# A change to a kernel

A Trainium2 kernel in Tile. Each change is traced through the code before it is run; then its result is given, and at the end why.

## The inputs

From the reference program:

~~~python
D_MODEL = 1024
BATCH = 1
SEQ = 1024
DEPTH = 2
EXPAND = 2
D_INNER = EXPAND * D_MODEL
N_HEADS = 8
HEAD_QK = D_MODEL // N_HEADS
HEAD_V = D_INNER // N_HEADS
QK_W = N_HEADS * HEAD_QK
CONV_K = 4
CHUNK = 64
NORM_EPS = 1e-6
N_MIXERS = 2
N_GDN = (DEPTH + 1) // 2
N_MLSTM = DEPTH // 2
GDN_IN = 2 * QK_W + 2 * D_INNER + 2 * N_HEADS
MLSTM_IN = 2 * QK_W + 3 * D_INNER + 2 * N_HEADS
kernel_name = 'hybrid_gdn_mlstm_interleaved'
_drawn_inputs = setup_inputs
def setup_inputs(seed: int = 0) -> dict:
    key = jax.random.key(seed)
    ks = jax.random.split(key, 16)
    nrm = jax.random.normal
    x = nrm(ks[0], (BATCH, SEQ, D_MODEL), jnp.float32)
    norm_w = 1.0 + 0.02 * nrm(ks[1], (DEPTH, D_MODEL), jnp.float32)
    final_norm_w = 1.0 + 0.02 * nrm(ks[2], (D_MODEL,), jnp.float32)
    gdn_w_in = nrm(ks[3], (N_GDN, D_MODEL, GDN_IN), jnp.float32) * D_MODEL ** -0.5
    gdn_conv_w = nrm(ks[4], (N_GDN, CONV_K, 2 * QK_W + D_INNER), jnp.float32) * CONV_K ** -0.5
    gdn_a_log = jnp.log(jax.random.uniform(ks[5], (N_GDN, N_HEADS), jnp.float32, 1.0, 16.0))
    dt = jnp.exp(jax.random.uniform(ks[6], (N_GDN, N_HEADS), jnp.float32, jnp.log(1e-3), jnp.log(1e-1)))
    gdn_dt_bias = dt + jnp.log(-jnp.expm1(-dt))
    gdn_norm_w = 1.0 + 0.02 * nrm(ks[7], (N_GDN, HEAD_V), jnp.float32)
    gdn_w_out = nrm(ks[8], (N_GDN, D_INNER, D_MODEL), jnp.float32) * D_INNER ** -0.5
    mlstm_w_in = nrm(ks[9], (N_MLSTM, D_MODEL, MLSTM_IN), jnp.float32) * D_MODEL ** -0.5
    mlstm_conv_w = nrm(ks[10], (N_MLSTM, CONV_K, 2 * QK_W), jnp.float32) * CONV_K ** -0.5
    mlstm_i_bias = 0.1 * nrm(ks[11], (N_MLSTM, N_HEADS), jnp.float32)
    mlstm_f_bias = jnp.linspace(3.0, 6.0, N_HEADS, dtype=jnp.float32)[None, :] + 0.1 * nrm(ks[12], (N_MLSTM, N_HEADS), jnp.float32)
    mlstm_norm_w = 1.0 + 0.02 * nrm(ks[13], (N_MLSTM, HEAD_V), jnp.float32)
    mlstm_w_out = nrm(ks[14], (N_MLSTM, D_INNER, D_MODEL), jnp.float32) * D_INNER ** -0.5
    return {'x': x, 'norm_w': norm_w, 'final_norm_w': final_norm_w,
            'gdn_w_in': gdn_w_in, 'gdn_conv_w': gdn_conv_w, 'gdn_a_log': gdn_a_log, 'gdn_dt_bias': gdn_dt_bias,
            'gdn_norm_w': gdn_norm_w, 'gdn_w_out': gdn_w_out,
            'mlstm_w_in': mlstm_w_in, 'mlstm_conv_w': mlstm_conv_w, 'mlstm_i_bias': mlstm_i_bias,
            'mlstm_f_bias': mlstm_f_bias, 'mlstm_norm_w': mlstm_norm_w, 'mlstm_w_out': mlstm_w_out}
def setup_inputs(seed=0):
    import zlib
    import numpy as np
    out = dict(_drawn_inputs(seed))
    spreads = {}
    factors = {'final_norm_w': 7.719, 'gdn_norm_w': 5.015, 'mlstm_i_bias': 64.0, 'mlstm_norm_w': 33.368}
    for name, (base, spread) in spreads.items():
        noise = np.random.default_rng([zlib.crc32(name.encode()), seed]).standard_normal(out[name].shape)
        drawn = base * np.exp(spread * noise) if base else spread * noise
        out[name] = __import__('jax').numpy.asarray(drawn.astype(out[name].dtype))
    for name, factor in factors.items():
        out[name] = (out[name] * factor).astype(out[name].dtype)
    return out
~~~

## The kernel

This version passes the check below. Parts that the changes do not touch are left out, as marked.

~~~python
from contextlib import ExitStack, contextmanager, nullcontext
from itertools import chain
import concourse.bass as bass
import concourse.tile as tile
from concourse import mybir
from concourse.masks import make_identity
from concourse._compat import with_exitstack
F32 = mybir.dt.float32
F32R = mybir.dt.float32r
BF16 = mybir.dt.bfloat16
AF = mybir.ActivationFunctionType
ALU = mybir.AluOpType
AX = mybir.AxisListType
PSUM = bass.MemoryType.PSUM
P = 128
T = 1024
D = 1024
NT = T // P
KT = D // P
H = 8
DK = 128
DV = 256
ET = DV // P
QK = H * DK
DI = H * DV
EPS = 1e-6
NEG = -1e30
BLK = 32
NB = P // BLK
NG4 = P // (NB * NT)
HT = 4
NORM0 = (4, 9)
NORM1 = ((-1, 4, 6), (-1, 9, 15))
RAW = 3
QB, AB = 4, 4
WB, GB = 2, 2
OUT0 = "k", "wraw"
VT = "ccpp", "ccbx"
ORDER = "o0 a0 h1 b0 o4 a4 o6 a6 b4 b6"
R8 = range(8)
LOOK = 2
VLO = (((1, 3, 6, 7), (1, 2, 3, 5, 7)), ((3, 6, 7), (1, 3, 5, 7)))
FIRST = {0: "g", 13: "g", 18: "g", 23: "g", 28: "g", 33: "p", 37: "p", 42: "b", 46: "b", 50: "b", 54: "bp", 60: "pr", 68: "s",
         72: "l", 74: "l", 76: "l", 78: "l"}
UNITS = ({u: "ss" for u in range(14, 27, 2)},
         {0: "v", 1: "v", 2: "vt", 3: "vp", 4: "p", 6: "p", 8: "p", 11: "s",
          **{u: "ss" for u in (13, 15, 17, 19, 22, 24, 26)}, 28: "s"})
PF, PM = {0: R8, 4: R8, 6: ()}, {0: (0, 2, 4, 6), 4: (0, 2, 4), 6: (0,)}
LASTENDS = ((4, 4), (6, 8), (8, 8))
KEYS = ((4, 9, 11, 14), (28, 31, 32, 35), (22, 25, 26, 29))
QUERIES = ((17, 20, 22, 30), (68, 71, 76, 76), (82, 82, 86, 91))
SOLVE = (27, 44, 32)
MERGE = ((78, 82), (86, 93), (86, 100))
TOKENS = ((37, 37, 81, 85), (71, 74, 97, 103), (64, 68, 107, 110))
SCAN = (91, 113, 102)
PACE = ((3, 3, 8), (4, 3, 10), (4, 3, 11))
BLOCKS = (101, 115, 114, 132)
XLOADS = (24, 116)
LAST = (156, 158, 157, 159)
TH = HT * P
@with_exitstack
def hybrid_kernel(ctx, tc, x_in, norm_w, final_norm_w, gdn_w_in, gdn_conv_w, gdn_a_log, gdn_dt_bias, gdn_norm_w,
# ... lines 63 to 66 left out
    V, A, G = nc.vector, nc.scalar, nc.gpsimd
    const = ctx.enter_context(tc.tile_pool(name="const", bufs=1))
    big = ctx.enter_context(tc.tile_pool(name="big", bufs=1))
    wp = ctx.enter_context(tc.tile_pool(name="wp", bufs=2))
    hp = ctx.enter_context(tc.tile_pool(name="hp", bufs=2))
    sp = ctx.enter_context(tc.tile_pool(name="sp", bufs=2))
    dp = ctx.enter_context(tc.tile_pool(name="dp", bufs=1, space=bass.MemoryType.DRAM))
    pw = ctx.enter_context(tc.tile_pool(name="pw", bufs=8, space=PSUM))
    banks = {"p": 2, "b": 1, "x": 1, "c": 2, "d": 2}
    def pwork(name, tag="b"):
        return pw.tile([P, 512], F32, tag=tag, bufs=banks[tag], name=name)
    x = [[big.tile([P, TH], F32, tag=f"x{k}_{i}", name=f"x{k}_{i}") for i in range(2)] for k in range(KT)]
    def x_of(k, c0, n):
        half, c = divmod(c0, HT)
        return x[k][half][:, c * P:(c + n) * P]
    def half_of(w, c0, i):
        return w[c0 // P][:, i * KT // 2:(i + 1) * KT // 2, :]
    def load_w(src, name):
        raw = wp.tile(list(src.shape), F32, tag="wraw", bufs=WB, name=f"{name}_raw")
        nc.sync.dma_start(raw, src)
        return raw
    def load_halves(w, c0, name):
        return [load_w(half_of(w, c0, i), f"{name}_{i}") for i in range(2)]
    def load_gates(w, name):
        raw = sp.tile([P, KT, 2 * H], F32, tag="t", bufs=2, name=f"{name}_raw")
        nc.sync.dma_start(raw, w)
        return raw
    def load_q(w, name):
        raw = wp.tile([P, KT, P], F32, tag="raw", bufs=RAW, name=f"{name}_raw")
        nc.sync.dma_start(raw, w[0])
        return raw
    for half in range(2):
# ... lines 99 to 101 left out
        if half == 0:
            nw_rows = sp.tile([2 * KT, P], F32, tag="w", name="nw_rows")
            nc.sync.dma_start(nw_rows, norm_w.rearrange("l (k p) -> (l k) p", p=P))
            wk0 = load_halves(gdn_w_in, QK, "gk0")
            wg0 = load_gates(gdn_w_gates, "ggate")
            wq0 = load_q(gdn_w_in, "gq0")
    ident = const.tile([P, P], F32, name="ident")
    make_identity(nc, ident)
    ones = const.tile([P, P], F32, name="ones")
    G.memset(ones, 1.0)
    tri = sp.tile([P, P], F32, tag="S", name="tri")
    G.affine_select(tri, ones, pattern=[[1, P]], compare_op=ALU.is_ge, fill=0.0, base=0, channel_multiplier=-1)
    tail = sp.tile([P, P], F32, tag="S", name="tail")
    G.affine_select(tail, ones, pattern=[[-1, P]], compare_op=ALU.is_gt, fill=0.0, base=0, channel_multiplier=1)
    cmask = const.tile([P, P], F32, name="cmask")
    G.memset(cmask, 0.0)
    G.affine_select(cmask, cmask, pattern=[[1, P]], compare_op=ALU.is_ge, fill=NEG, base=0, channel_multiplier=-1)
    dmask = const.tile([P, NB], F32, name="dmask")
    G.memset(dmask, 0.0)
    for b in range(NB):
        G.memset(dmask[b * BLK:(b + 1) * BLK, b:b + 1], 1.0)
    mhalf = const.tile([P, 8], F32, name="mhalf")
    G.memset(mhalf, -0.5)
    phalf = const.tile([P, 8], F32, name="phalf")
    G.memset(phalf, 0.5)
    unit = sp.tile([P, BLK // NG4 * BLK], F32, tag="w", name="unit")
# ... lines 128 to 130 left out
    unit_rows = dp.tile([P, BLK // NG4 * BLK], F32, name="unit_rows")
    nc.sync.dma_start(unit_rows, unit)
    def load_rows(name, *srcs):
        rows, n = sp.tile([P, P], F32, tag="w", name=f"{name}_rows"), 0
        for src, m in srcs:
            nc.sync.dma_start(rows[n:n + m], src)
            n += m
        return rows[:n]
    def columns(rows, name):
        n = rows.shape[0]
        ps = pwork(f"{name}_ps", "d")
        nc.tensor.transpose(ps[:, :n], rows, ident[:n, :n])
        cols = const.tile([P, n], F32, name=name)
        V.tensor_copy(cols, ps[:, :n])
        return cols
# ... lines 146 to 151 left out
    alog = const.tile([P, H], F32, name="alog")
    nc.sync.dma_start(alog, gdn_a_log[0].partition_broadcast(P))
    dtb = const.tile([P, H], F32, name="dtb")
    nc.sync.dma_start(dtb, gdn_dt_bias[0].partition_broadcast(P))
    ibias = const.tile([P, H], F32, name="ibias")
    nc.sync.dma_start(ibias, mlstm_i_bias[0].partition_broadcast(P))
    fbias = const.tile([P, H], F32, name="fbias")
# ... lines 159 to 161 left out
    def h_tile(part, k, half, name):
        return big.tile([P, TH], F32R, tag=h_tag(part, k, half), name=name)
    def squares_of(c0, n, name, tag, bufs, pool=()):
        accs = {}
        for k in range(KT):
            e = G if k in pool else V
            sq = hp.tile([P, TH], F32, name=f"{name}_sq{k}", **({"tag": tag, "bufs": bufs} if e in accs else
                         {"tag": "tt" if e is G else "nt", "bufs": 2}))[:, :n * P]
            A.activation(sq, x_of(k, c0, n), AF.Square)
            if e in accs:
                e.tensor_tensor(accs[e], accs[e], sq, ALU.add)
            else:
                accs[e] = sq
        return list(accs.values())
    def sums_of(accs, name, tag="b"):
        n = accs[0].shape[1] // P
        cs = pwork(f"{name}_cs", tag)[:, :len(accs) * n]
        for i, acc in enumerate(accs):
            for c in range(n):
                mm(cs[:, i * n + c:i * n + c + 1], acc[:, c * P:(c + 1) * P], ones[:, :1], start=True, stop=True)
        return [cs[:, i * n:(i + 1) * n] for i in range(len(accs))]
    def rstd_of(sums, name):
        n = sums[0].shape[1]
        rc = sp.tile([P, HT], F32, tag="rc", name=f"{name}_rc")[:, :n]
        V.tensor_scalar(rc, sums[0], 1.0 / D, EPS, ALU.mult, ALU.add)
        for cs in sums[1:]:
            V.scalar_tensor_tensor(rc, cs, 1.0 / D, rc, ALU.mult, ALU.add)
        G.tensor_tensor(rc, rc, mhalf[:, :n], ALU.pow)
        diag = hp.tile([P, HT, P], F32, tag="rowb", bufs=1, name=f"{name}_diag")[:, :n, :]
        V.tensor_tensor(diag, ident.unsqueeze(1).to_broadcast([P, n, P]), rc.unsqueeze(2).to_broadcast([P, n, P]),
                        ALU.mult)
        return diag
    def rows_of(diag, name, tag="b"):
        rs = pwork(f"{name}_rs", tag)[:, :diag.shape[1] * P]
        mm(rs, ones, diag.rearrange("p c t -> p (c t)"), start=True, stop=True)
        return rs
    def prenorm(layer, half, diag, tag="b"):
        rs = rows_of(diag, f"n{layer}_{half}", tag)
        for k in range(KT):
            hn = hp.tile([P, TH], F32, tag=("q", "acc")[layer], bufs=4 - layer, name=f"hn{layer}_{half}_{k}")
            V.scalar_tensor_tensor(hn, x[k][half], nwc[:, layer * KT + k:layer * KT + k + 1], rs, ALU.mult, ALU.mult)
            hi, lo = (h_tile(part, k, half, f"{part}{layer}_{k}_{half}") for part in ("hh", "hl"))
            h_hi[k][half], h_lo[k][half] = hi, lo
            A.copy(hi, hn)
            (V if k in VLO[layer][half] else G).tensor_tensor(lo, hn, hi.bitcast(F32), ALU.subtract)
    def split(raw, name, tiles=None, e=None, scale=None):
        shape = list(raw.shape)
        hi, lo = tiles or (wp.tile(shape, F32R, tag=f"ws_{n}", bufs=3, name=f"{name}_{n}") for n in ("hi", "lo"))
        if scale is None:
            A.copy(hi, raw)
            (e or G).tensor_tensor(lo, raw, hi.bitcast(F32), ALU.subtract)
        else:
            for k in range(shape[1]):
                c = scale[:, k:k + 1]
                A.activation(hi[:, k], raw[:, k], AF.Copy, scale=c)
                V.scalar_tensor_tensor(lo[:, k], raw[:, k], c, hi.bitcast(F32)[:, k], ALU.mult, ALU.subtract)
        return hi, lo
    def split_halves(w, c0, name, raws=None):
        return [split(t, f"{name}_{i}") for i, t in enumerate(raws or load_halves(w, c0, name))]
    def proj_half(parts, name, half, sink):
        ps = pwork(f"{name}_ps{half}", "p")
        for k in range(KT):
            hi, lo = parts[k // 4]
            for i, (w_, h_) in enumerate(((hi, h_hi), (hi, h_lo), (lo, h_hi))):
                mm(ps, w_[:, k % 4, :], h_[k][half], start=k == 0 and i == 0, stop=k == KT - 1 and i == 2)
            if k == KT - 1:
                sink(half, ps)
            yield
    def conv_silu(cw, ntile, tl, dst, name, done=None, after=None):
        col = lambda tap: cw[:, tap * ntile + tl:tap * ntile + tl + 1]
        edge = sp.tile([P, 3], F32, tag="last", bufs=3, name=f"{name}_edge")
# ... lines 233 to 248 left out
    def qk_sink(nm, cw, ntile, h, st, name, after=None):
        st[nm] = []
        def dst(half):
            st[nm].append(hp.tile([P, TH], F32, tag=nm, bufs=QB, name=f"{name}{nm}T{h}_{half}"))
            return st[nm][half]
        return conv_silu(cw, ntile, H + h if nm == "k" else h, dst, f"{name}{nm}{h}", st.setdefault(f"{nm}_done", []),
                         after)
    def first_qk(kparts, qraw, gates, cw, ntile, st, name, between, more=()):
        tiles = [wp.tile([P, KT, P], F32R, tag="raw", bufs=RAW, name=f"{name}q0_{n}") for n in ("hi", "lo")]
# ... lines 258 to 277 left out
    def load_wout():
        j, h = len(wos), H - 1
        raw = hp.tile([P, ET, DV], F32, tag="acc", bufs=3, name=f"wo{j}")
        nc.sync.dma_start(raw, mlstm_w_out[h, j])
        wos.append(split(raw, f"wo{j}", [wp.tile([P, ET, DV], F32R, tag=f"wo_{n}", bufs=4, name=f"wo{j}_{n}")
                                         for n in ("hi", "lo")]))
    def gate_chunk(g, gate, parts, cc, name):
        gp = pwork(f"{name}_gp", "d")
        for e in range(ET):
            nc.tensor.transpose(gp[:, e * P:(e + 1) * P], g[:, e * P:(e + 1) * P], ident)
        s_ = slice(cc * P, (cc + 1) * P)
        g3 = g.rearrange("p (e t) -> p e t", e=ET)
        V.tensor_tensor(g3, gp[:, :DV].rearrange("p (e t) -> p e t", e=ET), gate[:, :, s_], ALU.mult)
        if parts is not None:
            hi, lo = parts
            A.copy(hi[:, :, s_], g3)
            V.tensor_tensor(lo[:, :, s_], g3, hi.bitcast(F32)[:, :, s_], ALU.subtract)
        return g3
    def gated(name, half):
        lo = (wp, "raw", RAW) if half == 0 else (sp, "nd", 1)
        return [pool.tile([P, ET, TH], F32R, tag=tag, bufs=bufs, name=f"{name}_{n}")
                for n, (pool, tag, bufs) in (("hi", (wp, "raw", RAW)), ("lo", lo))]
# ... lines 300 to 313 left out
    def rms_factor(o_ps, extra, name):
        r = sp.tile([P, 1], F32, tag="r", bufs=4, name=f"{name}_r")
        junk = sp.tile([P, DV], BF16, tag="sqr", bufs=1, name=f"{name}_sq")
        A.activation(junk, o_ps[:, :DV], AF.Square, accum_out=r)
        V.scalar_tensor_tensor(r, r, 1.0 / DV, extra, ALU.mult, ALU.add)
        G.tensor_tensor(r, r, mhalf[:, :1], ALU.pow)
        return r
    def log1p_exp_neg_abs(t, name):
        z, s, s2, p = (sp.tile([P, H * NT], F32, tag=t, bufs=n, name=f"{name}_{t}") for t, n in
# ... lines 323 to 336 left out
    slots = []
    def new_blocks():
        blocks.clear()
        for name, k0, half in (("A11", 0, 0), ("A12", 4, 0), ("A21", 0, 1), ("A22", 4, 1)):
            blocks[name] = [(h_hi[k0 + k][half], h_lo[k0 + k][half]) for k in range(4)]
        slots[:] = ([(big, f"x{k}_{i}", 1) for k in range(KT) for i in range(2)]
                    + [(wp, t, 4) for t in ("wo_hi", "wo_lo") * 4])
    def put(name, k, t, e):
        res = []
        for part in ("hh", "hl"):
            pool, tag, bufs = (big, h_tag(part, k, 1), 1) if name == "S4" else slots.pop(0)
            res.append(pool.tile([P, TH], F32R, tag=tag, bufs=bufs, name=f"{name}{part}{k}"))
        A.copy(res[0], t)
        e.tensor_tensor(res[1], t, res[0].bitcast(F32), ALU.subtract)
        blocks.setdefault(name, []).append(res)
    def whole(e, t, parts):
        e.tensor_tensor(t, parts[0].bitcast(F32), parts[1].bitcast(F32), ALU.add)
    def add_parts(e, t, u, parts, op):
        e.tensor_tensor(t, u, parts[0].bitcast(F32), op)
        e.tensor_tensor(t, t, parts[1].bitcast(F32), op)
    def h_blocks(temps, engines):
        e1, e2, e3 = engines
        for k in range(4):
            a, b = temps(k)
            whole(V, a, blocks["A21"][k])
            add_parts(V, b, a, blocks["A22"][k], ALU.add)
            put("S1", k, b, e1)
            add_parts(V, a, a, blocks["A11"][k], ALU.subtract)
            put("S3", k, a, e3)
            add_parts(V, b, b, blocks["A11"][k], ALU.subtract)
            put("S2", k, b, e2)
            yield
    def last_block(temp, e):
        for k in range(4):
            a = temp(k)
            whole(V, a, blocks["A12"][k])
            add_parts(V, a, a, blocks["S2"][k], ALU.subtract)
            put("S4", k, a, e)
            yield
    def product(ps, block, parts, first=True):
        hi, lo = parts
        for k, (bhi, blo) in enumerate(blocks[block]):
            if k:
                yield
            for i, (w_, h_) in enumerate(((hi, bhi), (hi, blo), (lo, bhi))):
                mm(ps, w_[:, k, :], h_, start=first and k == 0 and i == 0, stop=k == 3 and i == 2,
                   skip_group_check=True)
    def load_columns(w, ca, cb, name, spare=False):
        raws = []
        for i in range(2):
            pool, tag, bufs = (hp, "kd1", 1) if spare and i else (wp, "raw", RAW)
            raw = pool.tile([P, 2, KT // 2, P], F32, tag=tag, bufs=bufs, name=f"{name}_raw{i}")
            for j, c0 in enumerate((ca, cb)):
                nc.sync.dma_start(raw[:, j], half_of(w, c0, i))
            raws.append(raw)
        return raws
    class Columns:
        def __init__(self, w, ca, cb, name, sink, sums=False, small=False):
            self.w, self.ca, self.cb, self.name, self.sink = w, ca, cb, name, sink
            self.sums, self.small = sums, small
        def load(self):
            if not self.small:
                self.raws = load_columns(self.w, self.ca, self.cb, self.name)
        def small_operands(self):
            blocks_ = [(c0, i) for c0 in (self.ca, self.cb) for i in range(2)]
            fetch = lambda n: load_w(half_of(self.w, *blocks_[n]), f"{self.name}_{n}")
            raw = fetch(0)
            for n in range(4):
                now, raw = raw, fetch(n + 1) if n < 3 else None
                yield split(now, f"{self.name}_{n}")
        def operands(self):
            if self.small:
                yield from self.small_operands()
                return
            part = lambda n, raw: split(raw, f"{self.name}_{n}")
            for e in range(2):
                top, bottom = (raw[:, e] for raw in self.raws)
                yield part(f"{e}0", top)
                yield part(f"{e}1", bottom)
                if self.sums:
                    V.tensor_tensor(bottom, bottom, top, ALU.subtract)
                    yield part(f"{e}2", bottom)
        def products(self):
            for e, tags in enumerate(("pp", "bx")):
# ... lines 421 to 423 left out
                yield
                yield from product(ps[1], "S1" if self.sums else "A21", top)
                yield
                for half in range(2):
                    if half == 0 or self.sums:
                        bottom = operand()
                    yield from product(ps[half], ("A12", "A22")[half], bottom, False)
                    self.sink(e, half, ps[half])
                    yield
    class Pair:
        spare = False
        def __init__(self, w, ca, cb, name, sink, dst=lambda e, half: None, u2=None, engines=None,
                     in_psum=(True, True), bank="x"):
            self.w, self.ca, self.cb, self.name, self.sink, self.dst = w, ca, cb, name, sink, dst
            self.engines, self.in_psum, self.bank = engines or (V, V), in_psum, bank
            self.u2 = u2 or (wp, "wraw", WB)
        def load(self):
            self.raws = load_columns(self.w, self.ca, self.cb, self.name, self.spare)
# ... lines 442 to 456 left out
        def products(self):
            name, sink, dst, at = self.name, self.sink, self.dst, 0
            pool, tag, bufs = self.u2
            u2 = pool.tile([P, TH], F32, tag=tag, bufs=bufs, name=f"{name}_u2")
            p1 = pwork(f"{name}_ps1", "p")
            yield from product(p1, "A11", operand())
            A.copy(u2, p1)
            yield
            p6 = pwork(f"{name}_ps6", "b")
            yield from product(p6, "S2", operand())
            V.tensor_tensor(u2, u2, p6, ALU.add)
            yield
            yield from product(p1, "A12", operand(), False)
            sink(0, 0, p1)
            yield
            u4 = wp.tile([P, TH], F32, tag="wraw", bufs=WB, name=f"{name}_u4")
            p5 = pwork(f"{name}_ps5", "p")
            yield from product(p5, "S1", operand())
            V.tensor_tensor(u4, u2, p5, ALU.add)
            yield
            p7 = pwork(f"{name}_ps7", self.bank)
            yield from product(p7, "S3", operand())
            c22 = dst(1, 1)
            c22 = u4 if c22 is None else c22
            V.tensor_tensor(c22, u4, p7, ALU.add)
            yield
            yield from product(p5, "S4", operand(), False)
            c12 = dst(1, 0)
            if c12 is None:
                c12 = p5 if self.in_psum[0] else hp.tile([P, TH], F32, tag="acc", bufs=3, name=f"{name}_c12")
            V.tensor_tensor(c12, u2, p5, ALU.add)
            sink(1, 0, c12)
            sink(1, 1, c22)
            yield
            yield from product(p7, "A22", operand(), False)
            c21 = dst(0, 1)
            if c21 is None:
                c21 = p7 if self.in_psum[1] else u2
            V.tensor_tensor(c21, u2, p7, ALU.add)
            sink(0, 1, c21)
            yield
    ready, sources = [], []
    def ahead(n):
        while len(ready) < n and sources:
            op = next(sources[0], None)
            if op is None:
                sources.pop(0)
            else:
                ready.append(op)
    def operand():
        ahead(LOOK + 1)
        return ready.pop(0)
    def sources_of(pairs):
        def of(i):
            if i + 1 < len(pairs):
                pairs[i + 1].load()
            yield from pairs[i].operands()
        return [of(i) for i in range(len(pairs))]
    scanned = {}
    @contextmanager
    def behind():
        with ExitStack() as stack:
            for ins in scanned.values():
                stack.enter_context(tc.issue_after(ins))
            yield
    def g_parts(src, heads, half, places, name, res, after=lambda: None):
        for n, (h, e) in enumerate((h, e) for h in heads for e in range(ET)):
            tag, bufs = (("q", QB), ("acc", 3))[n % 2]
            raw = hp.tile([P, TH], F32, tag=tag, bufs=bufs, name=f"{name}{half}_{h}{e}")
            with tc.issue_after(after().ins) if after() else nullcontext():
                nc.sync.dma_start(raw, src[h, e * P:(e + 1) * P, half * TH:(half + 1) * TH])
            hi, lo = places(n, f"{name}p{half}_{h}{e}")
            with behind():
                A.copy(hi, raw)
                V.tensor_tensor(lo, raw, hi.bitcast(F32), ALU.subtract)
            res[h, e] = hi, lo
            yield
# ... lines 534 to 552 left out
    def out_weights(w, heads, place, name, scale=None):
        pool, tag, bufs = place
        for jj in range(0, KT // 2, 2):
            for h in heads:
                for j in range(2):
                    raw = pool.tile([P, ET, DV], F32, tag=tag, bufs=bufs, name=f"{name}_{jj + j}_{h}_raw")
                    fetched.append(nc.sync.dma_start(raw, w[h, jj + j]))
                    yield split(raw, f"{name}_{jj + j}_{h}", scale=scale)
    def load_x(src, half):
        with tc.issue_after(fetched[-1].ins):
            for k in range(KT):
                x[k][half] = big.tile([P, TH], F32, tag=f"x{k}_{half}", name=f"y{k}_{half}")
                nc.sync.dma_start(x[k][half], src(k, half))
    def run(*gens):
        for gen in gens:
            for _ in gen:
                pass
    def steps_of(*gens):
        for gen in gens:
            yield from gen
    def do(gen, n=1):
        for _ in range(n):
            next(gen, None)
# ... lines 576 to 578 left out
    def gate_columns(raw, name, res):
        n = 2 * H
        wg = sp.tile([P, KT, 2 * n], F32R, tag="t", bufs=2, name=f"{name}_w")
# ... lines 582 to 584 left out
        for half in range(2):
            ps = pwork(f"{name}_ps{half}", "d")
            for k in range(KT):
# ... lines 588 to 590 left out
                if k == KT - 1:
                    row = hp.tile([2 * n, TH], F32, tag="acc", bufs=3, name=f"{name}_row{half}")
# ... lines 593 to 603 left out
    NG = H * NT
    gk = lambda name, tag: sp.tile([P, H * NT], F32, tag=tag, bufs=1, name=name)
    a_t, beta = gk("a_t", "gate0"), gk("beta", "gate1")
    gt = sp.tile([P, 2 * H, NT], F32, tag="td", bufs=1, name="gt")
    def gdn_gates():
        yield from gate_columns(wg0, "ggate", gt)
        V.tensor_tensor(hc(a_t), gt[:, :H, :], dtb.unsqueeze(2).to_broadcast([P, H, NT]), ALU.add)
        A.activation(hc(beta), gt[:, H:, :], AF.Exp, scale=-1.0)
        V.tensor_scalar(beta, beta, 1.0, None, ALU.add)
        V.reciprocal(beta, beta)
        lp = log1p_exp_neg_abs(a_t, "sp")
        V.scalar_tensor_tensor(a_t, a_t, 0.0, lp, ALU.max, ALU.add)
        A.activation(alog, alog, AF.Exp)
        V.scalar_tensor_tensor(hc(a_t), hc(a_t), -1.0, alog.unsqueeze(2).to_broadcast([P, H, NT]), ALU.mult, ALU.mult)
    gcs, nlam, ekd, dec = gk("gcs", "gate2"), gk("nlam", "gate3"), gk("ekd", "gate4"), gk("dec", "gate5")
    g_dram = dp.tile([2, H, T], F32, name="g_dram")
    def gdn_decay():
        cum = pwork("cum", "d")
        mm(cum[:, :NG], tri, a_t, start=True, stop=True)
        mm(cum[:, NG:2 * NG], tail, a_t, start=True, stop=True)
        mm(cum[:, 2 * NG:3 * NG], ones, a_t, start=True, stop=True)
        V.tensor_copy(gcs, cum[:, :NG])
        A.activation(nlam, cum[:, :NG], AF.Exp)
# ... lines 627 to 631 left out
        gr_sb = sp.tile([NG, P], F32, tag="xs", bufs=2, name="gr_sb")
        V.tensor_copy(gr_sb, gr_ps[:NG, :P])
        nc.sync.dma_start(g_dram[0].rearrange("h (c t) -> (h c) t", t=P), gr_sb)
        ge_sb = sp.tile([NG, P], F32, tag="xs", bufs=2, name="ge_sb")
# ... lines 636 to 639 left out
    def gdn_columns(h, st):
        st["vt"], st["v"] = {}, []
        def dst(e):
            def of(half):
                t = st["vt"][e, half] = hp.tile([P, TH], F32, tag="acc", bufs=3, name=f"gvT{h}_{e}_{half}")
                return t
            return of
        vs = [conv_silu(gcw, 32, 2 * H + 2 * h + e, dst(e), f"gv{h}_{e}") for e in range(ET)]
        v0 = 2 * QK + h * DV
        sinks_of = lambda *sinks: lambda e, half, src: sinks[e](half, src)
        if h == 0:
            return [Columns(gdn_w_in, v0, v0 + P, f"gv{h}", sinks_of(*vs), small=True)]
        k = qk_sink("k", gcw, 32, h, st, "g")
        q = qk_sink("q", gcw, 32, h, st, "g")
        first = Columns(gdn_w_in, QK + h * DK, v0, f"gkv{h}", sinks_of(k, vs[0]), sums=h > 1)
        if h == 1:
            return [first, Columns(gdn_w_in, h * DK, v0 + P, f"gvq{h}", sinks_of(q, vs[1]))]
        return [first, Pair(gdn_w_in, h * DK, v0 + P, f"gqv{h}", sinks_of(q, vs[1]), u2=(hp, "rowb", 1), in_psum=(True, False),
                            bank="b")]
    def gdn_z(h, st):
        st["gate"] = [None, None]
        def sink(e, half, src):
            if st["gate"][half] is None:
                st["gate"][half] = hp.tile([P, ET, TH], F32, tag="gate", bufs=GB, name=f"gz{h}_{half}")
            A.activation(st["gate"][half][:, e, :], src, AF.Silu)
        c0 = 2 * QK + DI + h * DV
        if h < 2:
            return Columns(gdn_w_in, c0, c0 + P, f"gzp{h}", sink, small=h == 0)
        return Pair(gdn_w_in, c0, c0 + P, f"gzp{h}", sink, in_psum=(True, False), bank="b")
    def gdn_tokens(h, st):
        for half in range(2):
            v = hp.tile([P, HT, DV], F32, tag="v", bufs=2, name=f"gv{h}_h{half}")
# ... lines 672 to 681 left out
    def squares_t(t, s, nm, h, half):
        tp = pwork(f"tp{nm}{h}_{half}", "d")
        for c in range(HT):
            nc.tensor.transpose(tp[:, c * P:(c + 1) * P], t[:, c * P:(c + 1) * P], ident)
        junk = sp.tile([P, P], BF16, tag="sqr", bufs=1, name=f"sqr{nm}{h}_{half}")
        for c in range(HT):
            A.activation(junk, tp[:, c * P:(c + 1) * P], AF.Square, accum_out=s[:, half * HT + c:half * HT + c + 1])
        return tp
    def decay_row(n, h, half):
        row = hp.tile([P, TH], F32, tag="rowb", bufs=1, name=f"growb{n}{h}_{half}")
        nc.sync.dma_start(row, g_dram[n, h, half * TH:(half + 1) * TH].partition_broadcast(P))
        return row
    def gdn_keys(h, st, halves):
        sk, b, irk, nb = (sp.tile([P, NT], F32, tag=n, name=f"{n}{h}") for n in ("sk", "b", "irk", "nb"))
        nd = sp.tile([P, BLK * BLK], F32, tag="nd", bufs=1, name=f"nd{h}")
        kds = hp.tile([P, 2, HT, P], F32, tag=f"kd{h % 2}", bufs=1, name=f"kd{h}")
        st.update(b=b, irk=irk, kd=[None] * 2, at=[None] * 2, nt=[None] * 2, tt=[None] * 2, nd=nd)
        for half in halves:
# ... lines 700 to 707 left out
            st["at"][half] = at = hp.tile([P, HT, P], F32, tag="at", bufs=AB, name=f"at{h}_{half}")
# ... lines 709 to 720 left out
            for c in range(HT):
                s_ = slice(c * P, (c + 1) * P)
                mm(kk[:, c, :], k[:, s_], k[:, s_], start=True, stop=True)
            st["nt"][half] = nt = hp.tile([P, HT, P], F32, tag="nt", bufs=2, name=f"nt{h}_{half}")
            for c in range(HT):
                V.scalar_tensor_tensor(nt[:, c, :], kk[:, c, :], nb[:, half * HT + c:half * HT + c + 1], at[:, c, :],
                                       ALU.mult, ALU.mult)
            nt_dram = dp.tile([HT, NB, BLK * BLK], F32, tag="nt", bufs=2, name=f"nt_dram{h}_{half}")
# ... lines 729 to 735 left out
    def gdn_queries(h, st):
        sq, eq = (sp.tile([P, NT], F32, tag=n, name=f"{n}{h}") for n in ("sq", "eq"))
        st["eq"] = eq
        for half in range(2):
            hs = slice(half * HT, half * HT + HT)
            q, k, at = st["q"][half], st["k"][half], st["at"][half]
            squares_t(q, sq, "q", h, half)
            V.tensor_scalar(eq[:, hs], sq[:, hs], 1e-6, EPS * DK, ALU.add, ALU.mult)
            dec_b = decay_row(1, h, half)
            yield
            kq = pwork(f"kq{h}_{half}", "d").rearrange("p (c i) -> p c i", c=HT)
            for c in range(HT):
                s_ = slice(c * P, (c + 1) * P)
                mm(kq[:, c, :], k[:, s_], q[:, s_], start=True, stop=True)
            V.tensor_tensor(at, kq, at, ALU.mult)
            G.tensor_tensor(q, q, dec_b, ALU.mult)
            yield
    def gdn_solve(h, st):
        nd = st["nd"].rearrange("p (j i) -> p j i", i=BLK)
        rows = sp.tile([P, BLK // NG4 * BLK], F32, tag="t", bufs=2, name=f"xr{h}")
# ... lines 756 to 761 left out
        for j in range(BLK - 1):
            m, n = j // NG4 + 1, BLK - 1 - j
            pr = sp.tile([P, m, n], F32, tag="td", bufs=1, name=f"pr{h}_{j}")
# ... lines 765 to 769 left out
        st["tb"] = dp.tile([NG4, NT, NB, BLK // NG4, BLK], F32, tag="tb", bufs=2, name=f"tb_dram{h}")
# ... lines 771 to 773 left out
        st["td"] = tds = sp.tile([P, NT, BLK], F32, tag="td", bufs=1, name=f"td{h}")
# ... lines 775 to 777 left out
    def gdn_merge(h, st, half):
        nt, td = st["nt"][half], st["td"][:, half * HT:(half + 1) * HT, :]
        st["tt"][half] = tt = hp.tile([P, HT, P], F32, tag="tt", bufs=2, name=f"tt{h}_{half}")
        t_ = sp.tile([P, HT, 64], F32, tag="t", name=f"t{h}_{half}")
# ... lines 782 to 787 left out
        def level(name, n, products):
            ps = pwork(f"{name}{h}_{half}", "d")[:, :HT * n].rearrange("p (c i) -> p c i", c=HT)
            for c in range(HT):
                for o, l, r in products:
                    mm(ps[o:o + n, c, :], l[:, c, :], r[:, c, :], start=True, stop=True)
            return ps
        xp = level("xp", 32, [(32, nt[:32, :, 32:64], t_[:32, :, :32]), (96, nt[64:96, :, 96:], t_[64:96, :, :32])])
        xs = sp.tile([P, HT, 32], F32, tag="xs", name=f"xs{h}_{half}")
# ... lines 796 to 805 left out
        xs = sp.tile([P, HT, 64], F32, tag="xs", name=f"xls{h}_{half}")
# ... lines 807 to 811 left out
    gg_dram = dp.tile([H, DV, T], F32, name="gg_dram")
    def gdn_scan(h, st):
        S = None
        def gate(c):
            half, cc = divmod(c, HT)
            g3 = gate_chunk(st["v"][half][:, cc, :], st["gate"][half], None, cc, f"go{h}_{c}")
            nc.sync.dma_start(gg_dram[h, :, c * P:(c + 1) * P].rearrange("(e p) t -> p e t", p=P), g3)
        for c in range(NT):
# ... lines 820 to 826 left out
            else:
                ks = pwork(f"ks{h}_{c}", "c")
                mm(ks[:, :DV], k[:, s_], S, start=True, stop=True)
                rr = sp.tile([P, DV], F32, tag="xs", bufs=2, name=f"rr{h}_{c}")
                scanned["V"] = V.scalar_tensor_tensor(rr, ks[:, :DV], col(nlam), v, ALU.mult, ALU.add).ins
                yield
            yp = pwork(f"y{h}_{c}", "c")
            mm(yp[:, :DV], st["tt"][half][:, cc, :], rr, start=True, stop=True)
            w = sp.tile([P, DV], F32, tag="w", name=f"w{h}_{c}")
            scanned["A"] = A.activation(w, yp[:, :DV], AF.Copy, scale=st["b"][:, c:c + 1]).ins
            yield
            Sn = None
            if c < NT - 1:
                spn = pwork(f"sn{h}_{c}", "c")
                mm(spn[:, :DV], st["kd"][half][:, cc, :], w, start=True, stop=True)
                Sn = sp.tile([P, DV], F32, tag="S", name=f"S{h}_{c}")
                if S is None:
# ... lines 844 to 848 left out
            if S is not None:
                mm(op[:, :DV], q[:, s_], S, start=True, stop=False)
            mm(op[:, :DV], st["at"][half][:, cc, :], w, start=S is None, stop=True)
            S = Sn
            r = rms_factor(op, st["eq"][:, c:c + 1], f"g{h}_{c}")
# ... lines 854 to 859 left out
    wo_place = lambda n, name: [wp.tile([P, TH], F32R, tag=t, bufs=4, name=f"{name}_{t}") for t in ("wo_hi", "wo_lo")]
    h_place = lambda k, half, name: [h_tile(part, k, half, f"{name}_{part}") for part in ("hh", "hl")]
    double = {}
    def gg_place(half):
        def of(n, name):
            if half == 0:
                return h_place(n, 0, name) if n < 8 else wo_place(n, name) if n < 12 else h_place(n - 12, 1, name)
            if n < 4:
                return h_place(n + 4, 1, name)
            if n < 8:
                tag = ("gate", "v")[n // 2 - 2]
                if n % 2 == 0:
                    double[tag] = [hp.tile([P, ET, TH], F32R, tag=tag, bufs=2, name=f"{name}_{i}") for i in ("hi", "lo")]
                return [t[:, n % 2, :] for t in double[tag]]
            return h_place(n - 8, 1, name) if n < 10 else wo_place(n, name) if n < 14 else h_place(n - 12, 1, name)
        return of
    with tc.manual_schedule(engines={mybir.EngineType.PE}):
# ... lines 877 to 884 left out
        def second_half(step):
            if step == NORM0[0]:
                diags.append(rstd_of(sums_of(accs[1], "n0_1"), "n0_1"))
            if step == NORM0[1]:
                prenorm(0, 1, diags[0])
                new_blocks()
                sources.extend(sources_of(cols))
            if step in (20, 28):
                ahead((step - 16) // 4)
# ... lines 894 to 897 left out
        def at_steps(steps, gen):
            for step in steps:
                plan.setdefault(step, []).append(gen)
        base, starts = 0, []
        for h in range(H):
            starts.append(base)
            base += (64, 96)[h] if h < 2 else 88
        end = base
        for h, (st, base) in enumerate(zip(sts, starts)):
            i = min(h, 2)
            b, (l, m, p) = SCAN[i] + base, PACE[i]
            scan = [b, b + m]
            for c in range(1, NT):
# ... lines 911 to 913 left out
        at_steps((2,), gdn_decay())
        for h, (st, base) in enumerate(zip(sts, starts)):
            i = min(h, 2)
            off = lambda steps: [base + n for n in steps]
            for half in range(2):
                at_steps(off(range(MERGE[i][half] - 4, MERGE[i][half] + 16, 4)), gdn_merge(h, st, half))
            at_steps(off(KEYS[i]), gdn_keys(h, st, range(2)))
            at_steps(off(QUERIES[i]), gdn_queries(h, st))
            at_steps(off(SOLVE[i] + n // 2 for n in range(BLK + 1)), gdn_solve(h, st))
            at_steps(off(TOKENS[i]), gdn_tokens(h, st))
        temps = lambda k: [wp.tile([P, TH], F32, tag="wraw", bufs=WB, name=f"hs{k}_{i}") for i in range(2)]
        def first_blocks():
            gen = h_blocks(temps, (G, V, G))
            for _ in range(4):
                with tc.issue_after(sts[0]["solved"].ins):
                    next(gen)
                yield
# ... lines 931 to 944 left out
        def x_halves():
            for half in range(2):
                load_x(x_src, half)
                yield
        at_steps([end + n for n in XLOADS], x_halves())
        def late():
            yield from out_heads(0, heads, gs[0], "gout")
            yield from out_heads(0, (H - 1,), gs[0], "gout7")
            yield from out_heads(1, range(H), gs[1], "gout")
    w1 = mlstm_w_in
    norms = [None, None]
    x_dram = dp.tile([KT, 2, P, TH], F32, name="x_dram")
    mg_dram = dp.tile([H - 1, DV, T], F32, name="mg_dram")
    def norm1(half, step):
        if step == NORM1[half][0]:
            norms[half] = squares_of(half * HT, HT, f"n1_{half}", "k", QB)
        if step == NORM1[half][1]:
            norms[half] = rstd_of(sums_of(norms[half], f"n1_{half}", "cb"[half]), f"n1_{half}")
        if step == NORM1[half][2]:
            prenorm(1, half, norms[half], "cb"[half])
            for k in range(KT):
                nc.sync.dma_start(x_dram[k, half], x[k][half])
    def v_parts(h, half, places=(None,) * 4):
        parts = []
        for i, place in enumerate(places):
            raw = wp.tile([P, 2, DV], F32, tag="wraw", bufs=WB, name=f"mv{h}_{half}{i}_raw")
            for e in range(ET):
                nc.sync.dma_start(raw[:, :, e * P:(e + 1) * P], w1[2 * QK // P + h * ET + e][:, 2 * i:2 * i + 2, :])
            if place and place[1] == 1:
                both = hp.tile([P, 2, 2, DV], F32R, tag=place[0], bufs=1, name=f"mv{h}_{half}{i}")
                tiles = [both[:, n] for n in range(2)]
            else:
                tiles = place and [hp.tile([P, 2, DV], F32R, tag=place[0], bufs=place[1], name=f"mv{h}_{half}{i}_{n}")
# ... lines 978 to 980 left out
    def mlstm_v(h, st, half, parts, tags):
        hi = hp.tile([P, HT, DV + 2], F32R, tag="v", bufs=2, name=f"mvhi{h}_{half}")
        G.tensor_copy(hi[:, :, DV:], ones[:, :2 * HT].rearrange("p (c n) -> p c n", n=2))
        if half == 0:
            t = sp.tile([P, HT, DV], F32R, tag="nd", bufs=1, name=f"mvlo{h}_{half}")
            lo = [t[:, c, :] for c in range(HT)]
        else:
            ts = [hp.tile([P, 2, DV], F32R, tag="nt", bufs=2, name=f"mvlo{h}_{half}{n}") for n in range(2)]
# ... lines 989 to 1001 left out
    def keys_pair(h, st):
        sinks = [qk_sink(nm, mcw, 16, h, st, "m") for nm in "kq"]
        return Pair(w1, QK + h * DK, h * DK, f"mkq{h}", lambda e, half, src: sinks[e](half, src))
    def values_pair(h, st):
        cs = st["cs"] = {}
        def sink(e, half, src):
            if (e, half) == (0, 0):
                src_, src = src, hp.tile([P, TH], F32, tag="acc", bufs=3, name=f"mv{h}_c11")
                A.copy(src, src_)
            cs[e, half] = src
        c0 = 2 * QK + h * DV
        return Pair(w1, c0, c0 + P, f"mv{h}", sink, u2=(hp, "at", AB), in_psum=(False, False))
    def value_tokens(h, st):
        for half in range(2):
            hi = hp.tile([P, HT, DV + 2], F32R, tag="v", bufs=2, name=f"mvhi{h}_{half}")
            G.tensor_copy(hi[:, :, DV:], ones[:, :2 * HT].rearrange("p (c n) -> p c n", n=2))
            if half == 0:
                t = sp.tile([P, HT, DV], F32R, tag="nd", bufs=1, name=f"mvlo{h}_{half}")
                los = [t[:, :2], t[:, 2:]]
            else:
                los = [hp.tile([P, 2, DV], F32R, tag="nt", bufs=2, name=f"mvlo{h}_{half}{n}") for n in range(2)]
# ... lines 1023 to 1034 left out
    def head_gates():
# ... lines 1036 to 1044 left out
        igr, lfr, b_r, m_r, mx = (sp.tile([NG, P], F32, tag=t, bufs=n, name=f"row{i}") for i, (t, n) in
# ... lines 1046 to 1054 left out
        er = hp.tile([1, 2 * NG], F32, tag="acc", bufs=3, name="er")
        V.tensor_copy(er, ep[:1, :2 * NG])
        me = sp.tile([1, NG], F32, tag="td", bufs=1, name="me")
# ... lines 1058 to 1065 left out
        mp = sp.tile([NG, 1], F32, tag="mp", bufs=1, name="mp")
# ... lines 1067 to 1079 left out
        V.tensor_copy(alpha, tp[:, :NG])
        st["gates"] = V.tensor_scalar(wkey, tp[:, NG:2 * NG], DK ** -0.5, None, ALU.mult)
        A.activation(em, tp[:, 2 * NG:3 * NG], AF.Square, scale=EPS ** 0.5)
        yield
    m_dram = dp.tile([2, NG, P], F32, name="m_dram")
    mrow = m_dram.rearrange("n (h c) t -> n h (c t)", c=NT)
    alpha, wkey, em = gk("alpha", "gate2"), gk("wkey", "gate3"), gk("em", "gate4")
    def gate_sinks(h, st):
        def gate(half):
            st.setdefault("gate", [None, None])
            if st["gate"][half] is None:
                st["gate"][half] = hp.tile([P, ET, TH], F32, tag="gate", bufs=GB, name=f"mg{h}_{half}")
            return st["gate"][half]
        def o_sink(e, half, src):
            A.activation(gate(half)[:, e, :], src, AF.Sigmoid)
        def z_sink(e, half, src):
            sz = src
            if h == 0:
                sz = hp.tile([P, TH], F32, tag="acc", bufs=3, name=f"msz{h}_{e}_{half}")
            A.activation(sz, src, AF.Silu)
            g = gate(half)[:, e, :]
            V.scalar_tensor_tensor(g, g, mnw[:, e:e + 1], sz, ALU.mult, ALU.mult)
        return o_sink, z_sink, lambda e, half: gate(half)[:, e, :]
    def gate_pairs(h, st):
        o_sink, z_sink, place = gate_sinks(h, st)
        c0 = 2 * QK + DI + h * DV
        return [Pair(w1, c0, c0 + P, f"mog{h}", o_sink, place), Pair(w1, c0 + DI, c0 + DI + P, f"mz{h}", z_sink)]
    def first_gates(st):
        o_sink, z_sink, _ = gate_sinks(0, st)
        for nm, c0, sink in (("mog", 2 * QK + DI, o_sink), ("mz", 2 * QK + 2 * DI, z_sink)):
            for e in range(ET):
                parts = split_halves(w1, c0 + e * P, f"{nm}0_{e}")
                for half in (1, 0):
                    yield from proj_half(parts, f"{nm}0_{e}", half, lambda half, ps: sink(e, half, ps))
    def parts_of(t, hi, lo, name, e=G):
        hi, lo = (hp.tile(list(t.shape), F32R, tag=tag, bufs=bufs, name=f"{name}_{n}") for (tag, bufs), n in ((hi, "hi"), (lo, "lo")))
        A.copy(hi, t)
        e.tensor_tensor(lo, t, hi.bitcast(F32), ALU.subtract)
        return hi, lo
    def mlstm_prepare(h, st):
        st.update(kd=[], at=[], int=[])
        ats = []
        for half in range(2):
# ... lines 1123 to 1125 left out
            rho_b = hp.tile([P, HT, P], F32, tag="rowb", bufs=1, name=f"rhob{h}_{half}")
            nc.sync.dma_start(rho_b.rearrange("p c t -> p (c t)"), mrow[0, h, hs].partition_broadcast(P))
            at = hp.tile([P, HT, P], F32, tag="acc", bufs=3, name=f"mat{h}_{half}")
# ... lines 1129 to 1136 left out
            lo = hp.tile([P, HT, P], F32R, tag="tt", bufs=2, name=f"mkd{h}_{half}_lo")
# ... lines 1138 to 1143 left out
        for half, at in enumerate(ats):
# ... lines 1145 to 1147 left out
            for c in range(HT):
                s_ = slice(c * P, (c + 1) * P)
                mm(gp_[:, c, :], k[:, s_], q[:, s_], start=True, stop=True)
            V.scalar_tensor_tensor(at, gp_, DK ** -0.5, at, ALU.mult, ALU.mult)
            st["at"].append(parts_of(at, ("at", AB), ("k", QB), f"mat{h}_{half}"))
            int_b = hp.tile([P, TH], F32, tag="acc", bufs=3, name=f"intb{h}_{half}")
            nc.sync.dma_start(int_b, mrow[1, h, hs].partition_broadcast(P))
            V.tensor_tensor(q, q, int_b, ALU.mult)
            ends = sp.tile([P, HT], F32, tag="ends", bufs=4, name=f"ends{h}_{half}")
# ... lines 1157 to 1159 left out
    def finish(c0, c1):
# ... lines 1161 to 1166 left out
        rs_sb = hp.tile([P, TH], F32, tag="q", bufs=QB, name=f"f{c0}_rs_sb")[:, :n * P]
# ... lines 1168 to 1175 left out
    def mlstm_scan(h, st):
        S = None
        st["g"] = []
        def gate(c, g):
            half, cc = divmod(c, HT)
            g3 = gate_chunk(g, st["gate"][half], st["g"][half], cc, f"mo{h}_{c}")
            if h < H - 1:
                nc.sync.dma_start(mg_dram[h, :, c * P:(c + 1) * P].rearrange("(e p) t -> p e t", p=P), g3)
        for c in range(NT):
# ... lines 1185 to 1190 left out
            def add(ps, w, fresh):
                hi, lo = (t[:, cc, :] for t in w[half])
                mm(ps[:, :DV + 2], hi, vhi, start=fresh, stop=False)
                mm(ps[:, :DV], hi, vlo, start=False, stop=False)
                mm(ps[:, :DV + 2], lo, vhi, start=False, stop=True)
            if c < NT - 1:
                spn = pwork(f"msn{h}_{c}", "c")
                add(spn, st["kd"], True)
                Sn = sp.tile([P, DV + 2], F32, tag="S", name=f"mS{h}_{c}")
# ... lines 1200 to 1208 left out
            S = Sn
            den = sp.tile([P, 1], F32, tag="den", bufs=4, name=f"den{h}_{c}")
# ... lines 1211 to 1213 left out
            g = sp.tile([P, DV], F32, tag="xs", bufs=2, name=f"mo{h}_{c}_g")
# ... lines 1215 to 1224 left out
    def mg_place(half):
        def of(n, name):
            k = (half * (H - 1) * ET + n) % (2 * KT)
            return h_place(k % KT, k // KT, name)
        return of
    loads = [g_parts(mg_dram, heads, half, mg_place(half), "lg", gss[half], lambda half=half: fetched[-10] if half else None)
             for half in range(2)]
    with tc.manual_schedule(engines={mybir.EngineType.PE}):
        k_parts = []
        def first_weights():
            k_parts.append(load_halves(w1, QK, "mk0"))
            for i, raw in enumerate(k_parts[0]):
                yield split(raw, f"mk0_{i}")
# ... lines 1238 to 1248 left out
        mkd = hp.tile([P, 2, HT, P], F32R, tag="kd0", bufs=1, name="mkd")
        st = {"v": []}
        mt_ = sp.tile([P, 2 * H, NT], F32, tag="td", bufs=1, name="mt")
# ... lines 1252 to 1255 left out
        temps = lambda k: [t for t in [wp.tile([P, 2, TH], F32, tag="raw", bufs=RAW, name=f"hs{k}")] for t in (t[:, 0], t[:, 1])]
        hb = h_blocks(temps, (V, V, V))
        lb = last_block(lambda k: hp.tile([P, TH], F32, tag="rowb", bufs=1, name=f"hc{k}"), V)
# ... lines 1259 to 1315 left out
_INS = ['x', 'norm_w', 'final_norm_w', 'gdn_w_in', 'gdn_conv_w', 'gdn_a_log', 'gdn_dt_bias', 'gdn_norm_w', 'gdn_w_out',
        'mlstm_w_in', 'mlstm_conv_w', 'mlstm_i_bias', 'mlstm_f_bias', 'mlstm_norm_w', 'mlstm_w_out', 'gdn_w_gates',
        'mlstm_w_gates']
_OUTS = [((D, T), 'float32')]
def channels_first(t):
    import numpy as _np
    return _np.ascontiguousarray(_np.asarray(t)[0].T)
# ... lines 1323 to 1337 left out
def kernel(**inputs):
# ... lines 1339 to 1343 left out
    for name in _INS:
        a = laid_out(name, inputs)
        arrays[f"in_{name}_dram"] = a
        args.append(nc.dram_tensor(f"in_{name}_dram", a.shape, mybir.dt.from_np(a.dtype), kind="ExternalInput").ap())
    for i, (shape, dtype) in enumerate(_OUTS):
        dt = mybir.dt.from_np(_np.dtype(dtype))
        args.append(nc.dram_tensor(f"out_{i}_dram", shape, dt, kind="ExternalOutput").ap())
# ... lines 1351 to 1355 left out
~~~

## The check

Each version is built for the chip and then run in the instruction-level simulator with its race detector on. The run must end, and the outputs must be finite and agree with the reference within bounds. A version can fail by a data race, a semaphore race, a deadlock, NaN or inf, wrong values, a read of memory that it has not written, or a refusal by the build. The simulator fills memory that was never written with NaN and refuses most reads of bytes that still belong to an earlier tile. Tile gives a tile its slot at its first write; tiles of one tag take their slots in the order in which the code first writes them, while other ready work may be reordered; a deadlock over slots is found when the kernel is built. The race detector takes semaphore waits and drains, with what follows from them, as order. Queue order serves between TensorE's matmuls and transposes, except in the row-tile case below; on another engine it does not order a compute instruction's write after an earlier compute instruction's read, whatever the distance. It also counts as data races, when nothing orders them, two engines on one PSUM bank and 32-partition quadrant, reads included; two matmuls from different row tiles of one tiling mode into one bank and quadrant; and two Pool instructions in which different Q7 cores both read or both write the same 16 partitions, the cores being counted from each operand's start partition. A wait on an engine's compute instruction covers its earlier compute instructions. Most reads of SBUF or PSUM bytes last written under another tensor's name are refused, padding included.

## Change 1, to the kernel above

~~~diff
--- before.py
+++ after.py
@@ -47,13 +47,13 @@
           **{u: "ss" for u in (13, 15, 17, 19, 22, 24, 26)}, 28: "s"})
 PF, PM = {0: R8, 4: R8, 6: ()}, {0: (0, 2, 4, 6), 4: (0, 2, 4), 6: (0,)}
 LASTENDS = ((4, 4), (6, 8), (8, 8))
-KEYS = ((4, 9, 11, 14), (28, 31, 32, 35), (22, 25, 26, 29))
-QUERIES = ((17, 20, 22, 30), (68, 71, 76, 76), (82, 82, 86, 91))
-SOLVE = (27, 44, 32)
-MERGE = ((78, 82), (86, 93), (86, 100))
-TOKENS = ((37, 37, 81, 85), (71, 74, 97, 103), (64, 68, 107, 110))
+KEYS = ((4, 9, 11, 14), (28, 31, 32, 35), (28, 31, 32, 35))
+QUERIES = ((17, 20, 22, 30), (68, 71, 76, 76), (78, 82, 86, 91))
+SOLVE = (27, 44, 38)
+MERGE = ((78, 82), (86, 93), (86, 98))
+TOKENS = ((37, 37, 81, 85), (71, 74, 97, 103), (64, 68, 103, 106))
 SCAN = (91, 113, 102)
-PACE = ((3, 3, 8), (4, 3, 10), (4, 3, 11))
+PACE = ((3, 3, 8), (4, 3, 10), (4, 3, 10))
 BLOCKS = (101, 115, 114, 132)
 XLOADS = (24, 116)
 LAST = (156, 158, 157, 159)
@@ -651,10 +651,11 @@
             return [Columns(gdn_w_in, v0, v0 + P, f"gv{h}", sinks_of(*vs), small=True)]
         k = qk_sink("k", gcw, 32, h, st, "g")
         q = qk_sink("q", gcw, 32, h, st, "g")
-        first = Columns(gdn_w_in, QK + h * DK, v0, f"gkv{h}", sinks_of(k, vs[0]), sums=h > 1)
         if h == 1:
-            return [first, Columns(gdn_w_in, h * DK, v0 + P, f"gvq{h}", sinks_of(q, vs[1]))]
-        return [first, Pair(gdn_w_in, h * DK, v0 + P, f"gqv{h}", sinks_of(q, vs[1]), u2=(hp, "rowb", 1), in_psum=(True, False),
+            return [Columns(gdn_w_in, QK + h * DK, v0, f"gkv{h}", sinks_of(k, vs[0])),
+                    Columns(gdn_w_in, h * DK, v0 + P, f"gvq{h}", sinks_of(q, vs[1]))]
+        return [Pair(gdn_w_in, v0, QK + h * DK, f"gvk{h}", sinks_of(vs[0], k), in_psum=(True, False), bank="b"),
+                Pair(gdn_w_in, h * DK, v0 + P, f"gqv{h}", sinks_of(q, vs[1]), u2=(hp, "rowb", 1), in_psum=(True, False),
                             bank="b")]
     def gdn_z(h, st):
         st["gate"] = [None, None]
@@ -901,7 +902,7 @@
         base, starts = 0, []
         for h in range(H):
             starts.append(base)
-            base += (64, 96)[h] if h < 2 else 88
+            base += (64, 96)[h] if h < 2 else 84
         end = base
         for h, (st, base) in enumerate(zip(sts, starts)):
             i = min(h, 2)
~~~

### Trace

1. The diff, hunk by hunk.
 - Constants: for i=2 (heads 2 to 7), KEYS, QUERIES, SOLVE, MERGE[1], the last two TOKENS and PACE move. These are positions in the manual TensorE order. LASTENDS, SCAN and GB are unchanged.
 - `gdn_columns`: for h>1, `Columns(..., sums=h > 1)` becomes `Pair(gdn_w_in, v0, QK + h * DK, ..., in_psum=(True, False), bank="b")`. It uses the default `u2` place (wp, "wraw", WB=2), plus "wraw" for `u4`, banks "p" and "b", and S2, S3 and S4.
 - Head stride: 88 becomes 84.

2. Stride. A product yields three times inside and its caller yields once after it, so a product takes 4 steps. A Pair has A11, S2, A12, S1, S3, S4 and A22: 7 products, 28 steps. The old head was 32 + 28 + 28 = 88, with Columns at 2 columns of 4 products. The new head is 3 x 28 = 84, so the constant agrees.

3. Do the sinks come in the right order, and is the right column paired with each? `sinks_of(vs[0], k)` gives e=0 to v0 and e=1 to k, matching ca=v0 and cb=QK+h*DK. The Pair calls sink(0,0), (1,0), (1,1), (0,1), so each column gets half 0 before half 1, which the shared `edge` tile needs. The operand for k half 0 is p5 in PSUM, for k half 1 it is u4, and for v0 half 1 it is u2. The unchanged q/v1 Pair hands its sinks the same kinds of source. The conv body is partly left out. Values look right.

4. Is k written before the keys step? Product n (from 1) ends at step 4n-1. Both k halves are sunk at step 23 (product 6), and v0 half 1 at 27. KEYS starts at 28. The q Pair starts at 28: q half 0 at 39, both v1 halves at 51, q half 1 at 55. TOKENS at 64 and QUERIES at 78 come later. SOLVE at 38 follows the last keys step at 35. Every consumer has its producer traced earlier.

5. PSUM. "p" has 2 buffers: p1 and p5. "b" has 1: p6, then p7. The only reader of p6, `V.tensor_tensor(u2, u2, p6, ALU.add)`, comes before p7 is written, and p7 ends with c21 = u2 because in_psum[1] is False. No bank is waited on by an instruction that must come later.

6. Slots of "k" (QB=4). Head h+2's k is made at 168+23=191 in head h's frame, while scan h starts at 102 with pace 10 over eight chunks, so chunk 7 begins near 172. This leaves a margin.

7. Slots of "wraw" (WB=2), the new user. Their order in a middle head h is: vk u2, vk u4, qv u4 (the qv u2 uses "rowb"), z u2, z u4, then head h+1's vk u2. Before the change, the wraw tile after z's two was head h+1's qv u4, deep in the next head. Now it is wanted at once. When are z's two slots released?
 z's u4 is c22, read by `A.activation(st["gate"][half][:, e, :], src, AF.Silu)` with e=1, half=1. z's u2 is c21, read by the same line with e=0, half=1. Both reads write gate half 1 of head h.

8. When does gate half 1 of head h get a slot? Tag "gate" has GB=2. The two halves of head h-1 fill both slots. Half 0 of head h takes the slot of half 0 of h-1; half 1 must have the slot of half 1 of h-1. Its last reader is `gate_chunk(... st["gate"][half] ...)` for chunk 7 of scan h-1. That call first does TensorE transposes into `gp` and then `V.tensor_tensor(g3, gp..., gate[:, :, s_], ALU.mult)`, so the release waits on TensorE instructions at that point of the manual order.

9. Numbers, in head h's frame (h=3). z runs over steps 56 to 83: u4 reaches its sink at 79, u2 at 83. Scan h-1 starts at 102-84=18. With pace 10, chunk 7 lies about 18+70=88. Chunk 7 yields after `rr` and after `w`, and only then comes the output product and the gate: with l=4, m=3 counted from 88, the end is 95. The lines building the steps (911 to 913) are left out. If 88 is instead the `w` step, the bare end is 91. For h=2, scan 1 starts at 113-96=17, which is close to the same.

10. What does TensorE meet before that? Head h+1's vk Pair starts at step 84. A11 fills p1 over steps 84 to 87, then `A.copy(u2, p1)` is u2's first write and needs a wraw slot. S2 goes to p6 over 88 to 91. At step 92, `product(p1, "A12", operand(), False)` writes p1 again, and must wait for the copy's read of p1.
 Chain: the A12 matmul (92) waits for `A.copy(u2, p1)`. That waits for a wraw slot held by z's u2 and u4. Those wait for their Silu reads, which wait for gate half 1. That waits for chunk 7's gate of scan h-1, whose transposes stand near 95 or later in TensorE's order, behind the A12 matmul. The Trainium skill's tensor engine page says matmuls start and complete in program order, and the manual schedule fixes that order, so the cycle closes if the gate step follows 92.

11. Did the old order have this cycle? Old scan h-1 started at 14 and chunk 7 came at 14+77=91, so z's buffers were held equally long. The next head opened with sums Columns, whose printed code takes no wraw (its raws use "raw"), so TensorE was free to reach chunk 7's gate. The change removes that freedom. It is not a copied pattern: z's Pair takes wraw too, but the wraw tile before it is the qv u4, consumed at step 51 by v1's conv.

12. Remaining places. v half 1 is written at 103, after chunk 7's nominal end. tt half 1 comes from merge at 94, after chunk 7's `yp` near 88 to 92. The added splits use the "raw" and "ws" tags as the other Pairs do; the `operands` body is left out. No new tile or tag enlarges SBUF. No unwritten read appears.

13. Weighing. Arithmetic, indices and readiness steps hold. The one serious find is the wraw/gate/TensorE cycle, beginning at head 3's first Pair. It depends on chunk 7's gate falling after step 92, which the printed pace suggests and the left-out step lines could still undo by a small margin. The forecast is a deadlock over slots, found at build.

Verdict before the run: it deadlocks (chance of passing: 32 in 100).

### Result

The version deadlocked.

~~~text
DeadlockException: Deadlock detected!
Tile gz2_1_3247 (needed by I-3248, InstActivation from kernel.py::665) is waiting for a slot of tag 'gate' of pool 'hp' (bufs=2); all of that tag's slots are held by gz1_1_2178, gz2_0_3132.
Tile gvk3_u2_3303 (needed by I-3346, InstTensorCopy from kernel.py::463) is waiting for a slot of tag 'wraw' of pool 'wp' (bufs=2); all of that tag's slots are held by gzp2_u2_3044, gzp2_u4_3138.
Tile xr3_3807 (needed by I-3808, InstDMACopy from kernel.py::757) is waiting for a slot of tag 't' of pool 'sp' (bufs=2); all of that tag's slots are held by t2_0_3283, t2_1_3429.
Tile gvk3_3_hi_3447 (needed by I-3449, InstTensorCopy from kernel.py::211) is waiting for a slot of tag 'ws_hi' of pool 'wp' (bufs=3); all of that tag's slots are held by gvk3_2_hi_3305, gvk3_5_hi_3354, gvk3_7_hi_3408.
Tile gzp3_raw0_3532 (needed by I-3533, InstDMACopy from kernel.py::390) is waiting for a slot of tag 'raw' of pool 'wp' (bufs=3); all of that tag's slots are held by gqv3_raw0_3204, gqv3_raw1_3207, gvk3_raw1_2916.
If the tiles on a line above must be live at the same time, raise bufs= for their tag or give some of them another tag.
  line 1352, in kernel: with tile.TileContext(nc, schedule_with_timeline_sim=True) as tc:
~~~

## Trying a fix

Step 10 found it: gvk3_u2_3303 lacks a "wraw" slot behind gzp2_u2_3044 and gzp2_u4_3138, and gz2_1_3247 waits for gz1_1_2178, whose gate stands behind that Pair's A12. The new Pair needs homes outside "wraw" for u2 and for u4, which S4 also awaits.

~~~diff
--- before.py
+++ after.py
@@ -434,8 +434,9 @@
         spare = False
         def __init__(self, w, ca, cb, name, sink, dst=lambda e, half: None, u2=None, engines=None,
-                     in_psum=(True, True), bank="x"):
+                     in_psum=(True, True), bank="x", u4=None):
             self.w, self.ca, self.cb, self.name, self.sink, self.dst = w, ca, cb, name, sink, dst
             self.engines, self.in_psum, self.bank = engines or (V, V), in_psum, bank
             self.u2 = u2 or (wp, "wraw", WB)
+            self.u4 = u4 or (wp, "wraw", WB)
         def load(self):
             self.raws = load_columns(self.w, self.ca, self.cb, self.name, self.spare)
@@ -470,5 +471,6 @@
             sink(0, 0, p1)
             yield
-            u4 = wp.tile([P, TH], F32, tag="wraw", bufs=WB, name=f"{name}_u4")
+            pool, tag, bufs = self.u4
+            u4 = pool.tile([P, TH], F32, tag=tag, bufs=bufs, name=f"{name}_u4")
             p5 = pwork(f"{name}_ps5", "p")
             yield from product(p5, "S1", operand())
@@ -655,5 +657,6 @@
             return [Columns(gdn_w_in, QK + h * DK, v0, f"gkv{h}", sinks_of(k, vs[0])),
                     Columns(gdn_w_in, h * DK, v0 + P, f"gvq{h}", sinks_of(q, vs[1]))]
-        return [Pair(gdn_w_in, v0, QK + h * DK, f"gvk{h}", sinks_of(vs[0], k), in_psum=(True, False), bank="b"),
+        return [Pair(gdn_w_in, v0, QK + h * DK, f"gvk{h}", sinks_of(vs[0], k), u2=(hp, "at", AB), in_psum=(True, False),
+                     bank="b", u4=(hp, "rowb", 1)),
                 Pair(gdn_w_in, h * DK, v0 + P, f"gqv{h}", sinks_of(q, vs[1]), u2=(hp, "rowb", 1), in_psum=(True, False),
                             bank="b")]
~~~

At step 3 "at" holds three decay tiles at most, so u2 takes the fourth until 27, before the keys at 28. "rowb" is free after the queries' step 91, which is 7 here; u4 uses it from 15 to 23. Both tags have 2 KiB slots, so no space is added. The risks are the left-out last scan steps, which fix when "at" slots return, and a hidden wait on "rowb" or "acc". Chance of passing: 68 in 100.

The patched version passed the check.

The run confirms that the new Pair, its step constants and the stride of 84 pass once `u2` and `u4` leave "wraw"; it was not run on a chip. This cures the fault and keeps the change. It gives up the spare "at" slot and the gap in "rowb", whose users may now wait for these tiles. That the gate stands behind A12, and how many "at" slots are held, rested on left-out step lines. No run moved `u2` alone and left `u4` in "wraw", so the need to move `u4` is not proven.

## Why change 1 failed

The rule comes from the message: a tile waits for a slot of its tag, and all slots are held. That is fatal where every holder's release needs a TensorE instruction that the manual order puts behind a TensorE instruction waiting on the work that lacks the slot. Before the change, `Columns(..., sums=h > 1)` opened the head: it is not `small`, so it loads through "raw", and its printed path takes no "wraw". TensorE could reach the gate's transposes.

On a chip. The build stops while the instructions are being ordered, so no program exists and nothing reaches a chip.

The trace in hindsight. Step 10 decided it, on the slots counted in steps 7 and 8. Step 5 is false in "No bank is waited on by an instruction that must come later": the A12 matmul waits on `p1`'s bank for `A.copy(u2, p1)`, a leg of the cycle, as step 10 itself says. Step 9 rested on left-out step lines for the end of the last chunk (95 or 91), and the message names neither the TensorE leg nor the step. The cycle closed, which speaks for a gate step after 92. Steps 2, 3 and 4, on the stride, values and readiness, were not reached by the first run; the patched version keeps their constants and passed.

To carry over. When a stage in a manual TensorE order is swapped for one that takes a slot of a shared tag, list the tiles now holding that tag and follow their last readers through the tags they wait for. Check whether any of those waits needs a TensorE instruction placed after the new stage's first TensorE instruction that waits for its slot.
